# A change to a kernel

A Trainium2 kernel in Tile for eight cores. Each change is traced through the code before it is run; then its result is given, and at the end why.

## The inputs

From the reference program:

~~~python
D_MODEL = 1024
BATCH = 1
SEQ = 4096
DEPTH = 1
CHUNK = 64
EPS = 1e-6
DN_HEADS = 4
DN_HEAD_DIM = 128
DN_WIDTH = DN_HEADS * DN_HEAD_DIM
CONV_K = 4
SW_HEADS = 8
SW_KV_HEADS = 2
SW_GROUP = SW_HEADS // SW_KV_HEADS
SW_HEAD_DIM = 64
SW_WIDTH = SW_HEADS * SW_HEAD_DIM
SW_KV_WIDTH = SW_KV_HEADS * SW_HEAD_DIM
WINDOW = 128
WINDOW_CHUNKS = WINDOW // CHUNK
ROPE_THETA = 10000.0
D_MIX = DN_WIDTH + SW_WIDTH
IN_SPLITS = (DN_WIDTH, DN_WIDTH, DN_WIDTH, DN_WIDTH, DN_HEADS, DN_HEADS,
             SW_WIDTH, SW_KV_WIDTH, SW_KV_WIDTH, SW_WIDTH)
IN_COLS = int(sum(IN_SPLITS))
IN_OFFSETS = [int(o) for o in np.cumsum(IN_SPLITS)[:-1]]
kernel_name = "hybrid_gated_deltanet_swa_sink_sandwich"
_drawn_inputs = setup_float32
def setup_float32(seed: int = 0) -> dict:
    key = jax.random.key(0)
    ks = jax.random.split(key, 12)
    x = jax.random.normal(ks[0], (BATCH, SEQ, D_MODEL), jnp.float32)
    pre_norm_w = 1.0 + 0.05 * jax.random.normal(ks[1], (DEPTH, D_MODEL), jnp.float32)
    w_in = jax.random.normal(ks[2], (DEPTH, D_MODEL, IN_COLS), jnp.float32) * D_MODEL ** -0.5
    conv_w = jax.random.normal(ks[3], (DEPTH, CONV_K, 3 * DN_WIDTH), jnp.float32) * CONV_K ** -0.5
    a_init = jax.random.uniform(ks[4], (DEPTH, DN_HEADS), jnp.float32, 1.0, 16.0)
    dn_a_log = jnp.log(a_init)
    dt = jnp.exp(jax.random.uniform(ks[5], (DEPTH, DN_HEADS), jnp.float32,
                                    np.log(1e-3), np.log(1e-1)))
    dn_dt_bias = dt + jnp.log(-jnp.expm1(-dt))
    dn_out_norm_w = 1.0 + 0.05 * jax.random.normal(ks[6], (DEPTH, DN_HEAD_DIM), jnp.float32)
    sw_sinks = 0.5 * jax.random.normal(ks[7], (DEPTH, SW_HEADS), jnp.float32)
    w_out = jax.random.normal(ks[8], (DEPTH, D_MIX, D_MODEL), jnp.float32) * D_MIX ** -0.5
    post_norm_w = 1.0 + 0.05 * jax.random.normal(ks[9], (DEPTH, D_MODEL), jnp.float32)
    return {"x": x, "pre_norm_w": pre_norm_w, "w_in": w_in, "conv_w": conv_w,
            "dn_a_log": dn_a_log, "dn_dt_bias": dn_dt_bias, "dn_out_norm_w": dn_out_norm_w,
            "sw_sinks": sw_sinks, "w_out": w_out, "post_norm_w": post_norm_w}
def setup_float32(seed=0):
    import zlib
    import numpy as np
    out = dict(_drawn_inputs(seed))
    spreads = {}
    factors = {'sw_sinks': 64.0}
    for name, (base, spread) in spreads.items():
        noise = np.random.default_rng([zlib.crc32(name.encode()), seed]).standard_normal(out[name].shape)
        drawn = base * np.exp(spread * noise) if base else spread * noise
        out[name] = __import__('jax').numpy.asarray(drawn.astype(out[name].dtype))
    for name, factor in factors.items():
        out[name] = (out[name] * factor).astype(out[name].dtype)
    return out
def setup_inputs():
    return {k: jnp.asarray(v).astype(jnp.bfloat16) for k, v in setup_float32(0).items()}
~~~

## The kernel

This version passes the check below.

~~~python
from contextlib import ExitStack
import numpy as np
from concourse import bass, mybir
from concourse.replica_groups import get_cc_xor_peer_info
BF = mybir.dt.bfloat16
F32 = mybir.dt.float32
A = mybir.AluOpType
AF = mybir.ActivationFunctionType
AX = mybir.AxisListType
T = 256
NW = 2
HALO = 64
W0 = 3
D = 1024
NEG = -1.0e30
LEVELS = ((1, 2), (2, 8), (8, 32), (32, 128))
C_Q, C_K, C_V, C_ZA, C_BA, C_QB, C_KB, C_VB, C_ZB = 0, 512, 1024, 1536, 2048, 2056, 2568, 2696, 2824
ALL = [list(range(8))]
def input_shard_spec():
    return {}
def _const_f32():
    i = np.arange(128)
    tri = (i[:, None] <= i[None, :]).astype(np.float32)
    ones = np.ones((128, 128), np.float32)
    return np.concatenate([tri, ones], 1)
def _const_misc():
    i = np.arange(128)
    j, k = i[:, None], i[None, :]
    cols = [np.eye(128), np.where(j > k, NEG, 0.0)]
    for b, big in LEVELS:
        cols.append(((j // big == k // big) & (j // b < k // b)).astype(np.float32))
    rot = np.zeros((64, 64))
    for a in range(32):
        rot[a, a + 32] = -1.0
        rot[a + 32, a] = 1.0
    for g in range(2):
        dup = np.zeros((128, 128))
        dup[g * 64 + (i % 64), i] = 1.0
        r = np.zeros((128, 128))
        r[g * 64:(g + 1) * 64, :] = np.concatenate([rot.T, rot.T], 1)
        cols += [dup, r]
    rf = np.zeros((128, 128))
    rf[:64, :64] = rot.T
    rf[64:, 64:] = rot.T
    cols.append(rf)
    cols.append(np.ones((128, 128)))
    return np.concatenate(cols, 1).astype(np.float32)
def _const_trig():
    pos = np.arange(-HALO, 4096, dtype=np.float64)
    p = np.arange(128) % 32
    ang = (10000.0 ** (-p * 2.0 / 64.0))[:, None] * pos[None, :]
    return np.stack([np.cos(ang), np.sin(ang)], 1).astype(np.float32)
def kernel(tc, ins, outs):
    nc = tc.nc
    with ExitStack() as es:
        _body(tc, nc, es, ins, outs)
def _body(tc, nc, es, ins, outs):
    cst = es.enter_context(tc.sbuf_pool(name="cst", bufs=1))
    wk = es.enter_context(tc.sbuf_pool(name="wk", bufs=1))
    pools = {n: es.enter_context(tc.psum_pool(name="ps" + n, bufs=b)) for n, b in (("A", 3), ("B", 3), ("C", 2))}
    x, w_in = ins["x"], ins["w_in"]
    out = outs[0]
    ACT, DVE, POOL, SP = nc.scalar, nc.vector, nc.gpsimd, nc.sync
    clk = [0.0]
    class _Tensor:
        def _cost(self, o, rows):
            n = 1
            for d in o.shape[1:]:
                n *= d
            clk[0] += max(30.0, n * 0.52) * (4 if rows.dtype == F32 else 1)
        def matmul(self, out_, lhsT, rhs, **kw):
            self._cost(out_, lhsT)
            return nc.tensor.matmul(out_, lhsT=lhsT, rhs=rhs, **kw)
        def transpose(self, out_, in_, identity):
            self._cost(out_, in_)
            return nc.tensor.transpose(out_, in_, identity)
    PE = _Tensor()
    def ptile(shape, dt=F32, tag="A"):
        return pools[tag].tile(shape, dt, name="ps" + tag, tag="ps" + tag)
    def run(*gens):
        live = [[0.0, g_] for g_ in gens]
        for e_ in live:
            e_[0] = clk[0]
        while live:
            pick = next((e_ for e_ in live if e_[0] <= clk[0]), None)
            if pick is None:
                pick = min(live, key=lambda e_: e_[0])
                clk[0] = pick[0]
            try:
                lat = next(pick[1])
                pick[0] = clk[0] + lat
            except StopIteration:
                live.remove(pick)
    def seq(*gens):
        for g_ in gens:
            yield from g_
    flags = set()
    def wait_flag(f):
        while f not in flags:
            yield 300.0
    def set_flag(f):
        flags.add(f)
        yield 0.0
    pid = nc.partition_id()
    NC = T // 64
    groups = {"id": -1, "prev": [], "cur": [], "load": None}
    sets = {0: "natural_log_exp_and_others", 1: "silu_and_others"}
    def _after(late, early):
        tc.add_manual_dep(late.ins, early.ins.name, mybir.DependencyInfo(mybir.DependencyClass.NoSync, mybir.DependencyReason.DATA), reason="act table")
    def act(out_, in_, func, grp=0, **kw):
        G = groups
        if grp != G["id"]:
            G["id"] = grp
            G["prev"], G["cur"] = G["cur"], []
            G["load"] = ACT.preload_act_table_set(sets[grp % 2])
            for p_ in G["prev"]:
                _after(G["load"], p_)
        r_ = ACT.activation(out_, in_, func, **kw)
        _after(r_, G["load"])
        G["cur"].append(r_)
        return r_
    cur = {"g": 0}
    def lx(out_, in_, func, **kw):
        return act(out_, in_, func, grp=cur["g"], **kw)
    def load_x(w):
        t0 = w * 8 * T
        h = wk.tile([64, D], BF, name="xh", bufs=2)
        m = [wk.tile([128, D], BF, name="yo" if w else "xn", bufs=2) for _ in range(T // 128)]
        for t in range(T // 128):
            SP.dma_start(out=m[t][:], in_=x[0, bass.ds(pid * T + (t0 + t * 128), 128), :])
        if w == 0:
            SP.dma_start(out=h[:], in_=x[0, bass.ds((pid * T + (4096 - HALO)) % 4096, HALO), :])
        else:
            SP.dma_start(out=h[:], in_=x[0, bass.ds(pid * T + (t0 - HALO), HALO), :])
        return h, m
    xt = {0: load_x(0)}
    t_f = nc.inline_tensor(_const_f32(), name="c_f32")
    t_m = nc.inline_tensor(_const_misc(), name="c_misc")
    t_t = nc.inline_tensor(_const_trig(), name="c_trig")
    first = np.zeros((8, 128, 1), np.float32)
    first[1:] = 1.0
    t_h = nc.inline_tensor(first, name="c_first")
    fm = np.zeros((8, 1, 128), np.float32)
    fm[0, 0, :64] = NEG
    t_fm = nc.inline_tensor(fm, name="c_fm")
    W = cst.tile([128, 8, 3336], BF, name="W")
    wv = w_in[0].rearrange("(k p) c -> p k c", p=128)
    def load_w(c0, c1):
        SP.dma_start(out=W[:, :, c0:c1], in_=wv[:, :, c0:c1])
    load_w(C_K, C_K + 256)
    load_w(C_K + 256, C_V)
    cf = cst.tile([128, 256], F32, name="cf")
    SP.dma_start(out=cf[:], in_=t_f[:, :])
    tri, ones_f = cf[:, 0:128], cf[:, 128:256]
    nm = 12
    cm = cst.tile([128, nm, 128], BF, name="cm")
    POOL.dma_start(out=cm[:].rearrange("p a b -> p (a b)"), in_=t_m[:, :])
    ident, negm = cm[:, 0, :], cm[:, 1, :]
    lvm = [cm[:, 2 + i, :] for i in range(4)]
    dup = [(cm[:, 6 + 2 * g, :], cm[:, 7 + 2 * g, :]) for g in range(2)]
    rfull = cm[:, 10, :]
    ones_b = cm[:, 11, :]
    hm = cst.tile([64, 1], F32, name="hm")
    SP.dma_start(out=hm[:], in_=t_h[bass.ds(pid, 1), 0:64, :].rearrange("a p f -> p (a f)"))
    fmf = cst.tile([1, 128], F32, name="fmf")
    SP.dma_start(out=fmf[:], in_=t_fm[bass.ds(pid, 1), :, :].rearrange("a p f -> p (a f)"))
    fmb = cst.tile([1, 128], BF, name="fmb")
    DVE.tensor_copy(fmb[:], fmf[:])
    trig = []
    for w in range(NW):
        tb = wk.tile([128, 2, HALO + T], BF, name="trb", bufs=2)
        POOL.dma_start(out=tb[:], in_=t_t[:, :, bass.ds(pid * T + w * 8 * T, HALO + T)])
        trig.append(tb)
    vec = cst.tile([64, 128], BF, name="vec")
    DVE.memset(vec[:], 0)
    SP.dma_start(out=vec[0:8, :], in_=ins["pre_norm_w"][0, :].rearrange("(k p) -> k p", p=128))
    SP.dma_start(out=vec[8:56, :], in_=ins["conv_w"][0, :, :].rearrange("i (c p) -> (i c) p", p=128))
    SP.dma_start(out=vec[56:57, :], in_=ins["dn_out_norm_w"][:, :])
    pv = ptile([128, 64], BF)
    PE.transpose(pv[:], vec[:], ident[0:64, 0:64])
    vecT = cst.tile([128, 64], F32, name="vecT")
    DVE.tensor_copy(vecT[:], pv[:])
    wpre, cw, wn = vecT[:, 0:8], vecT[:, 8:56], vecT[:, 56:57]
    sk = cst.tile([128, 4], BF, name="sk")
    for hh in range(2):
        SP.dma_start(out=sk[hh * 64:(hh + 1) * 64, :], in_=ins["sw_sinks"][0:1, :].rearrange("a (p h) -> a p h", h=2)[0, :, hh].partition_broadcast(64))
    ab = cst.tile([128, 8], BF, name="ab")
    SP.dma_start(out=ab[:, 0:4], in_=ins["dn_a_log"][0, :].partition_broadcast(128))
    SP.dma_start(out=ab[:, 4:8], in_=ins["dn_dt_bias"][0, :].partition_broadcast(128))
    sink = cst.tile([128, 4], F32, name="sink")
    DVE.tensor_copy(sink[:], sk[:])
    dtb = cst.tile([128, 4], F32, name="dtb")
    DVE.tensor_copy(dtb[:], ab[:, 4:8])
    nea = cst.tile([128, 4], F32, name="nea")
    act(nea[:], ab[:, 0:4], AF.Exp, grp=0)
    DVE.tensor_scalar(out=nea[:], in0=nea[:], scalar1=-1.0, scalar2=None, op0=A.mult)
    epc = cst.tile([128, 4], F32, name="epc")
    DVE.memset(epc[:, 0:1], 1e-6)
    DVE.memset(epc[:, 1:2], 1.28e-10)
    DVE.memset(epc[:, 2:3], 1.0)
    eps6, epso, one = epc[:, 0:1], epc[:, 1:2], epc[:, 2:3]
    xt[1] = load_x(1)
    for c0, c1 in ((C_Q, C_K), (C_V, C_ZA), (C_BA, C_BA + 8), (C_ZA, C_BA), (C_ZB, 3336), (C_QB, C_ZB)):
        load_w(c0, c1)
    wpost = cst.tile([128, D], BF, name="wpost")
    SP.dma_start(out=wpost[:], in_=ins["post_norm_w"][0, :].partition_broadcast(128))
    ev = cst.tile([128, 9, 1024], BF, name="ev")
    DVE.memset(ev[:, 0, 0:512], 0)
    qbd = [cst.tile([128, NC, 2, 64], BF, name=f"qbd{i}") for i in range(2)]
    for t_ in qbd:
        DVE.memset(t_[:], 0)
    diag = cst.tile([128, 12, 4, 128], BF, name="diag")
    for ct in (4, 5, 6, 7, 0, 1, 2, 3, 8, 9, 10, 11):
        POOL.tensor_tensor(out=diag[:, ct], in0=ident.unsqueeze(1).to_broadcast([128, 4, 128]),
                           in1=cw.rearrange("p (i c) -> p c i", c=12)[:, ct, :].unsqueeze(2).to_broadcast([128, 4, 128]), op=A.mult)
    def rstd_of(ss, np_, scale):
        l = wk.tile([128, 1], F32, name="rl", bufs=4)
        lx(l[0:np_, :], ss, AF.Ln, scale=scale, bias=eps6[0:np_, :])
        r = wk.tile([128, 1], F32, name="rr", bufs=4)
        lx(r[0:np_, :], l[0:np_, :], AF.Exp, scale=-0.5)
        return r
    st = [dict() for _ in range(NW)]
    def front_x(w):
        S = st[w]
        hT = wk.tile([128, 8, HALO + T], BF, name="hT", bufs=2)
        S["hT"] = hT
        h, m = xt[w]
        for src, np_, off in tuple((m[t][:], 128, HALO + t * 128) for t in range(T // 128)) + ((h[:], 64, 0),):
            junk = wk.tile([128, D], BF, name="snd")
            ss = wk.tile([128, 1], F32, name="ss", bufs=4)
            ACT.activation(junk[0:np_, :], src, AF.Square, accum_out=ss[0:np_, :])
            r = rstd_of(ss[0:np_, :], np_, 1.0 / D)
            if off == 0 and w == 0:
                DVE.tensor_scalar(out=r[0:64, :], in0=r[0:64, :], scalar1=hm[:], scalar2=None, op0=A.mult)
            DVE.tensor_scalar(out=src, in0=src, scalar1=r[0:np_, :], scalar2=None, op0=A.mult)
            p = ptile([128, 8, 128], BF)
            for k in range(8):
                PE.transpose(p[:, k, 0:np_], src[:, k * 128:(k + 1) * 128], ident[0:np_, 0:np_])
            DVE.tensor_tensor(out=hT[:, :, off:off + np_], in0=p[:, :, 0:np_], in1=wpre.unsqueeze(2).to_broadcast([128, 8, np_]), op=A.mult)
    def proj(hT, c0, lo, n, tag="B"):
        p = ptile([128, 512], F32, tag)
        for k in range(8):
            PE.matmul(p[:, 0:n], lhsT=W[:, k, c0:c0 + 128], rhs=hT[:, k, lo:lo + n], start=(k == 0), stop=(k == 7))
        return p
    def front_dn(w, raw):
        S = st[w]
        hT = S["hT"]
        KQ = wk.tile([128, 4, 2, T], BF, name="KQ", bufs=2)
        VT = wk.tile([128, 4, T], BF, name="VT", bufs=2)
        S["KQ"], S["VT"] = KQ, VT
        def conv(item):
            ct, kind, h, xs = item
            pc = ptile([128, 512], F32, "C")
            for i in range(4):
                PE.matmul(pc[:, 0:T], lhsT=diag[:, ct, i, :], rhs=xs[:, i:i + T], start=(i == 0), stop=(i == 3))
            dst = VT[:, h, :] if kind == 2 else KQ[:, h, kind, :]
            if raw:
                (DVE.tensor_copy if h % 2 else ACT.copy)(dst, pc[:, 0:T])
            else:
                lx(dst, pc[:, 0:T], AF.Silu)
        pend = []
        for c0, kind in ((C_K, 0), (C_Q, 1), (C_V, 2)):
            for h in range(4):
                p = proj(hT, c0 + h * 128, HALO - 3, T + 3)
                xs = wk.tile([128, T + 4], BF, name="xs", bufs=3)
                (ACT.copy if h % 2 else DVE.tensor_copy)(xs[:, 0:T + 3], p[:, 0:T + 3])
                pend.append(((c0 + h * 128) // 128, kind, h, xs))
                if len(pend) > 1:
                    conv(pend.pop(0))
                yield 0.0
        conv(pend.pop(0))
        yield 0.0
    def silu_dn(w):
        S = st[w]
        for h in range(4):
            kq = S["KQ"][:, h].rearrange("p a t -> p (a t)")
            lx(kq, kq, AF.Silu)
            yield 700.0
        for h in range(0, 4, 2):
            vt = S["VT"][:, h:h + 2, :]
            lx(vt, vt, AF.Silu)
            yield 700.0
    def front_z(w):
        S = st[w]
        hT = S["hT"]
        za = wk.tile([128, 4, T], BF, name="za", bufs=2)
        zb = wk.tile([128, 4, T], BF, name="zb", bufs=2)
        S["za"], S["zb"] = za, zb
        for c0, z in ((C_ZA, za), (C_ZB, zb)):
            for h in range(4):
                p = proj(hT, c0 + h * 128, HALO, T)
                lx(z[:, h, :], p[:, 0:T], AF.Silu)
                yield 0.0
    def front_sw(w, tag):
        S = st[w]
        hT, tb = S["hT"], trig[w]
        n = HALO + T
        p = proj(hT, C_KB, 0, n, tag)
        kc = wk.tile([128, 2, HALO + T], BF, name="kc", bufs=1)
        for cs in range(2):
            DVE.tensor_tensor(out=kc[:, cs, :], in0=p[:, 0:n], in1=tb[:, cs, :], op=A.mult)
        yield 0.0
        vb = wk.tile([128, NC, 128], BF, name="vb", bufs=2)
        S["vb"] = vb
        p = ptile([128, 512], F32, tag)
        for c in range(NC):
            for k in range(8):
                PE.matmul(p[:, c * 128:(c + 1) * 128], lhsT=hT[:, k, c * 64:c * 64 + 128], rhs=W[:, k, C_VB:C_VB + 128], start=(k == 0), stop=(k == 7))
        ACT.copy(vb[:].rearrange("p c d -> p (c d)"), p[:])
        yield 0.0
        kr = wk.tile([128, 2, HALO + T], BF, name="kr", bufs=2)
        S["kr"] = kr
        for g in range(2):
            d, r = dup[g]
            p = ptile([128, 512], F32, tag)
            PE.matmul(p[:, 0:n], lhsT=d, rhs=kc[:, 0, :], start=True, stop=False)
            PE.matmul(p[:, 0:n], lhsT=r, rhs=kc[:, 1, :], start=False, stop=True)
            ACT.copy(kr[:, g, :], p[:, 0:n])
            yield 0.0
        S["ob"] = wk.tile([128, 4, T], BF, name="ob", bufs=2)
        flags.add(("sw", w))
    def swa_lane(w, lane):
        yield from wait_flag(("sw", w))
        S = st[w]
        hT, tb, kr, vb, zb, ob = S["hT"], trig[w], S["kr"], S["vb"], S["zb"], S["ob"]
        tag = "BC"[lane]
        R = 1800.0
        for p4 in (lane, lane + 2):
            g = p4 // 2
            p = proj(hT, C_QB + p4 * 128, HALO, T, tag)
            qc = wk.tile([128, 2, T], BF, name="qc", bufs=2)
            for cs in range(2):
                DVE.tensor_tensor(out=qc[:, cs, :], in0=p[:, 0:T], in1=tb[:, cs, HALO:HALO + T], op=A.mult)
            yield R
            p2 = ptile([128, T], F32, tag)
            PE.matmul(p2[:], lhsT=ident, rhs=qc[:, 0, :], start=True, stop=False)
            PE.matmul(p2[:], lhsT=rfull, rhs=qc[:, 1, :], start=False, stop=True)
            qb_ = qbd[lane]
            for hh in range(2):
                sl = slice(hh * 64, hh * 64 + 64)
                ACT.copy(qb_[sl, :, hh, :], p2[sl].rearrange("p (c t) -> p c t", t=64))
            yield R
            ps = ptile([128, NC, 128], F32, tag)
            for c in range(NC):
                firstc = w == 0 and c == 0
                PE.matmul(ps[:, c, :], lhsT=qb_[:, c].rearrange("p h t -> p (h t)"), rhs=kr[:, g, c * 64:c * 64 + 128], start=True, stop=not firstc)
                if firstc:
                    PE.matmul(ps[:, c, :], lhsT=ones_b[0:1, :], rhs=fmb[:], start=False, stop=True)
            mx = wk.tile([128, NC], F32, name="mx", bufs=2)
            DVE.tensor_reduce(out=mx[:], in_=ps[:], op=A.max, axis=AX.X)
            skc = sink[:, p4:p4 + 1].to_broadcast([128, NC])
            nmx = wk.tile([128, NC], F32, name="nmx", bufs=2)
            DVE.scalar_tensor_tensor(out=nmx[:], in0=mx[:], scalar=0.125, in1=skc, op0=A.mult, op1=A.max)
            DVE.tensor_scalar(out=nmx[:], in0=nmx[:], scalar1=-1.0, scalar2=None, op0=A.mult)
            yield 600.0
            pe = wk.tile([128, NC, 128], BF, name="pe", bufs=2)
            sm = wk.tile([128, NC], F32, name="sm", bufs=2)
            for c in range(NC):
                lx(pe[:, c, :], ps[:, c, :], AF.Exp, scale=0.125, bias=nmx[:, c:c + 1], accum_out=sm[:, c:c + 1])
            es_ = wk.tile([128, NC], F32, name="es_", bufs=2)
            lx(es_[:], nmx[:], AF.Exp, bias=sink[:, p4:p4 + 1])
            yield 600.0
            DVE.tensor_tensor(out=es_[:], in0=es_[:], in1=sm[:], op=A.add)
            ri = wk.tile([128, NC], F32, name="ri", bufs=2)
            DVE.reciprocal(ri[:], es_[:])
            POOL.tensor_tensor(out=pe[:], in0=pe[:], in1=ri[:].unsqueeze(2).to_broadcast([128, NC, 128]), op=A.mult)
            yield 3000.0
            pt = ptile([128, NC, 2, 64], BF, tag)
            for c in range(NC):
                PE.transpose(pt[:, c].rearrange("p h t -> p (h t)"), pe[:, c, :], ident)
            pT = wk.tile([128, NC, 2, 64], BF, name="pT", bufs=2)
            ACT.copy(pT[:].rearrange("p a h t -> p (a h t)"), pt[:].rearrange("p a h t -> p (a h t)"))
            yield R
            for hh in range(2):
                po = ptile([128, NC, 64], F32, tag)
                sl = slice(hh * 64, hh * 64 + 64)
                for c in range(NC):
                    PE.matmul(po[sl, c, :], lhsT=vb[:, c, g * 64:(g + 1) * 64], rhs=pT[:, c, hh, :], start=True, stop=True)
                DVE.tensor_tensor(out=ob[sl, p4, :].rearrange("p (c t) -> p c t", t=64), in0=po[sl], in1=zb[sl, p4, :].rearrange("p (c t) -> p c t", t=64), op=A.mult)
            yield 0.0
    NU = T // 128
    NT = 4 * NU
    def dn_gates(w):
        S = st[w]
        hT, KQ = S["hT"], S["KQ"]
        ksq = wk.tile([128, 4, T], BF, name="um", bufs=2)
        qsq = wk.tile([128, 4, T], BF, name="qsq", bufs=2)
        S["qsq"] = qsq
        DVE.tensor_tensor(out=ksq[:], in0=KQ[:, :, 0], in1=KQ[:, :, 0], op=A.mult)
        pm = ptile([128, 64])
        for u in range(NU):
            for k in range(8):
                PE.matmul(pm[:, u * 8:u * 8 + 8], lhsT=hT[:, k, HALO + u * 128:HALO + (u + 1) * 128], rhs=W[:, k, C_BA:C_BA + 8], start=(k == 0), stop=(k == 7))
        yield 0.0
        ps = ptile([128, 64])
        for h in range(4):
            for u in range(NU):
                PE.matmul(ps[:, h * NU + u:h * NU + u + 1], lhsT=ksq[:, h, u * 128:(u + 1) * 128], rhs=ones_b[:, 0:1], start=True, stop=True)
        z = wk.tile([128, 2, 4, NU], F32, name="z")
        pmv = pm[:, 0:8 * NU].rearrange("p (u a h) -> p a h u", u=NU, a=2)
        DVE.tensor_tensor(out=z[:, 0], in0=pmv[:, 1], in1=dtb[:].unsqueeze(2).to_broadcast([128, 4, NU]), op=A.add)
        DVE.tensor_scalar(out=z[:, 1], in0=pmv[:, 0], scalar1=-1.0, scalar2=None, op0=A.mult)
        e = wk.tile([128, 2, 4, NU], F32, name="e")
        DVE.scalar_tensor_tensor(out=e[:], in0=z[:], scalar=-1.0, in1=z[:], op0=A.mult, op1=A.max)
        lx(e[:], e[:], AF.Exp, scale=-1.0)
        lx(e[:], e[:], AF.Ln, bias=one)
        sp = wk.tile([128, 2, 4, NU], F32, name="sp")
        DVE.scalar_tensor_tensor(out=sp[:], in0=z[:], scalar=0.0, in1=e[:], op0=A.max, op1=A.add)
        g = wk.tile([128, 4, NU], F32, name="g")
        DVE.tensor_tensor(out=g[:], in0=sp[:, 0], in1=nea[:].unsqueeze(2).to_broadcast([128, 4, NU]), op=A.mult)
        ls = wk.tile([128, NT], F32, name="ls")
        lx(ls[:], ps[:, 0:NT], AF.Ln, bias=eps6)
        lc = wk.tile([128, NT], F32, name="lc")
        DVE.tensor_tensor(out=lc[:], in0=sp[:, 1].rearrange("p h u -> p (h u)"), in1=ls[:], op=A.add)
        vs = wk.tile([128, NT], F32, name="vs")
        lx(vs[:], ls[:], AF.Exp, scale=0.5)
        yield 3500.0
        pg = ptile([128, 64])
        gf = g[:].rearrange("p h u -> p (h u)")
        PE.matmul(pg[:, 0:NT], lhsT=tri, rhs=gf, start=True, stop=True)
        PE.matmul(pg[:, 32:32 + NT], lhsT=ones_f, rhs=gf, start=True, stop=True)
        eG = wk.tile([128, NT], F32, name="eG")
        lx(eG[:], pg[:, 0:NT], AF.Exp)
        gl = wk.tile([128, NT], F32, name="gl")
        lx(gl[:], pg[:, 32:32 + NT], AF.Exp)
        bj = wk.tile([128, NT], F32, name="bj")
        DVE.tensor_tensor(out=bj[:], in0=pg[:, 0:NT], in1=lc[:], op=A.add)
        DVE.tensor_scalar(out=bj[:], in0=bj[:], scalar1=-1.0, scalar2=None, op0=A.mult)
        ct = wk.tile([128, NT], F32, name="ct")
        DVE.tensor_tensor(out=ct[:], in0=pg[:, 32:32 + NT], in1=bj[:], op=A.add)
        lx(ct[:], ct[:], AF.Exp)
        for h in range(4):
            POOL.tensor_tensor(out=qsq[:, h], in0=KQ[:, h, 1], in1=KQ[:, h, 1], op=A.mult)
        yield 0.0
        S.update(g=g, vs=vs, eG=eG, gl=gl, bj=bj, ct=ct)
    def dn_tok(w):
        S = st[w]
        KQ, VT = S["KQ"], S["VT"]
        pk = ptile([128, NT, 128], BF)
        pv_ = ptile([128, NT, 128], BF)
        for h in range(4):
            for u in range(NU):
                PE.transpose(pk[:, h * NU + u, :], KQ[:, h, 0, u * 128:(u + 1) * 128], ident)
        yield 0.0
        for h in range(4):
            for u in range(NU):
                PE.transpose(pv_[:, h * NU + u, :], VT[:, h, u * 128:(u + 1) * 128], ident)
        ke = wk.tile([128, NT, 128], BF, name="ke", bufs=1)
        kt = wk.tile([128, NT, 128], BF, name="kt")
        vp = wk.tile([128, NT, 128], BF, name="vp")
        def bc(t):
            return t[:].unsqueeze(2).to_broadcast([128, NT, 128])
        DVE.tensor_tensor(out=ke[:], in0=pk[:], in1=bc(S["eG"]), op=A.mult)
        DVE.tensor_tensor(out=kt[:], in0=pk[:], in1=bc(S["ct"]), op=A.mult)
        DVE.tensor_tensor(out=vp[:], in0=pv_[:], in1=bc(S["vs"]), op=A.mult)
        S.update(ke=ke, kt=kt, vp=vp)
        yield 0.0
    def dn_intra(w):
        S = st[w]
        KQ, g, bj = S["KQ"], S["g"], S["bj"]
        EG = wk.tile([128, NT, 128], BF, name="EG")
        DC = wk.tile([128, NT, 128], BF, name="DC", bufs=1)
        UK = wk.tile([128, NT, 128], BF, name="UK")
        UQ = wk.tile([128, NT, 128], BF, name="UQ")
        qe = EG
        S.update(UK=UK, UQ=UQ, qe=qe)
        gf = g[:].rearrange("p h u -> p (h u)")
        for q in range(NT // 4):
            pg = ptile([128, 4, 128])
            for j in range(4):
                n = q * 4 + j
                PE.matmul(pg[:, j, :], lhsT=gf[:, n:n + 1].to_broadcast([128, 128]), rhs=tri, start=(j == 0), stop=True, skip_group_check=True)
            lx(EG[:, q * 4:q * 4 + 4, :], pg[:], AF.Exp)
            yield 800.0
            PE.matmul(pg[:], lhsT=ident, rhs=negm.unsqueeze(1).to_broadcast([128, 4, 128]), start=False, stop=True, skip_group_check=True)
            for j in range(4):
                n = q * 4 + j
                lx(DC[:, n, :], pg[:, j, :], AF.Exp, bias=bj[:, n:n + 1])
            yield 0.0
        flags.add(("intra", w))
        for n2 in range(NT // 2):
            pk = ptile([128, 2, 2, 128])
            for j in range(2):
                h, u = divmod(n2 * 2 + j, NU)
                us = slice(u * 128, (u + 1) * 128)
                PE.matmul(pk[:, j], lhsT=KQ[:, h, 0, us], rhs=KQ[:, h, :, us], start=True, stop=True)
            for a, ua in enumerate((UK, UQ)):
                DVE.tensor_tensor(out=ua[:, n2 * 2:n2 * 2 + 2, :], in0=pk[:, :, a], in1=DC[:, n2 * 2:n2 * 2 + 2, :], op=A.mult)
            yield 0.0
        for h in range(4):
            DVE.tensor_tensor(out=qe[:, h * NU:(h + 1) * NU, :], in0=KQ[:, h, 1, :].rearrange("p (u t) -> p u t", t=128), in1=EG[:, h * NU:(h + 1) * NU, :], op=A.mult)
    def dn_inv(w):
        S = st[w]
        UK = S["UK"]
        V = [None] * (NT // 4)
        VTr = [None] * (NT // 4)
        Um = []
        def mkum(l):
            um = wk.tile([128, NT, 128], BF, name="um", bufs=2)
            eng = POOL if l else DVE
            eng.tensor_tensor(out=um[:], in0=UK[:], in1=lvm[l].unsqueeze(1).to_broadcast([128, NT, 128]), op=A.mult)
            Um.append(um)
        mkum(0)
        mkum(1)
        ib = ident.unsqueeze(1).to_broadcast([128, 4, 128])
        def mm4(lhs, rhs):
            p = ptile([128, 4, 128])
            for j in range(4):
                PE.matmul(p[:, j, :], lhsT=lhs(j), rhs=rhs(j), start=True, stop=True)
            return p
        def newt():
            return wk.tile([128, 4, 128], BF, name="vv", bufs=8)
        for q in range(NT // 4):
            s = slice(q * 4, q * 4 + 4)
            v = newt()
            DVE.tensor_tensor(out=v[:], in0=ib, in1=Um[0][:, s, :], op=A.subtract)
            p = mm4(lambda j: Um[0][:, q * 4 + j, :], lambda j: ident)
            vt = newt()
            DVE.tensor_tensor(out=vt[:], in0=ib, in1=p[:], op=A.subtract)
            V[q], VTr[q] = v, vt
            yield 0.0
        for l in range(1, 4):
            if l > 1:
                mkum(l)
            NQ = range(NT // 4)
            xn, zc = [None] * len(NQ), list(V)
            for q in NQ:
                p = mm4(lambda j: Um[l][:, q * 4 + j, :], lambda j: VTr[q][:, j, :])
                xn[q] = newt()
                ACT.mul(xn[q][:], p[:], -1.0)
                yield 350.0
            for _ in range(3):
                for q in NQ:
                    p = mm4(lambda j: xn[q][:, j, :], lambda j: zc[q][:, j, :])
                    zn = newt()
                    DVE.tensor_tensor(out=zn[:], in0=p[:], in1=V[q][:], op=A.add)
                    zc[q] = zn
                    yield 350.0
            for q in NQ:
                V[q] = zc[q]
                if l < 3:
                    pt = ptile([128, 4, 128], BF)
                    for j in range(4):
                        PE.transpose(pt[:, j, :], zc[q][:, j, :], ident)
                    vt = newt()
                    ACT.copy(vt[:], pt[:])
                    VTr[q] = vt
                    yield 350.0
        S["V"] = V
        kcn = []
        for q in range(NT // 4):
            p = mm4(lambda j: S["ke"][:, q * 4 + j, :], lambda j: V[q][:, j, :])
            kc = wk.tile([128, 4, 128], BF, name="kcn", bufs=2)
            ACT.mul(kc[:], p[:], -1.0)
            kcn.append(kc)
            yield 0.0
        S["kcn"] = kcn
    def dn_scan(w):
        S = st[w]
        V, kcn, vp, kt, UQ, qe, gl = (S[k] for k in ("V", "kcn", "vp", "kt", "UQ", "qe", "gl"))
        ol = wk.tile([128, 4, T], BF, name="ol", bufs=2)
        qf = wk.tile([128, 4, T], BF, name="qf", bufs=2)
        snd = wk.tile([128, 2, 4, 128], BF, name="snd")
        S.update(ol=ol, qf=qf, snd=snd)
        SP_ = [None] * 4
        for u in range(NU):
            wts = [None] * 4
            for h in range(4):
                n = h * NU + u
                q, j = divmod(n, 4)
                us = slice(u * 128, (u + 1) * 128)
                sp = SP_[h]
                pw = ptile([128, 2, 128])
                if u == 0:
                    PE.matmul(pw[:, 0, :], lhsT=V[q][:, j, :], rhs=vp[:, n, :], start=True, stop=True)
                    PE.matmul(pw[:, 1, :], lhsT=kcn[q][:, j, :], rhs=ident, start=True, stop=True)
                else:
                    PE.matmul(pw[:, 0, :], lhsT=V[q][:, j, :], rhs=vp[:, n, :], start=True, stop=False)
                    PE.matmul(pw[:, 0, :], lhsT=kcn[q][:, j, :], rhs=sp[:, 0, :], start=False, stop=True)
                    PE.matmul(pw[:, 1, :], lhsT=kcn[q][:, j, :], rhs=sp[:, 1, :], start=True, stop=True)
                wt = wk.tile([128, 2, 128], BF, name="wt", bufs=5)
                ACT.copy(wt[:], pw[:])
                wts[h] = wt
                yield 200.0
            for h in range(4):
                n = h * NU + u
                us = slice(u * 128, (u + 1) * 128)
                sp, wt = SP_[h], wts[h]
                pq = ptile([128, 2, 128])
                for a in range(2):
                    lhs = None if (u == 0 and a == 0) else (ident if u == 0 else sp[:, a, :])
                    if lhs is not None:
                        PE.matmul(pq[:, a, :], lhsT=lhs, rhs=qe[:, n, :], start=True, stop=False)
                    PE.matmul(pq[:, a, :], lhsT=wt[:, a, :], rhs=UQ[:, n, :], start=lhs is None, stop=True)
                ACT.copy(ol[:, h, us], pq[:, 0, :])
                ACT.copy(qf[:, h, us], pq[:, 1, :])
                pn = ptile([128, 2, 128])
                PE.matmul(pn[:], lhsT=kt[:, n, :], rhs=wt[:], start=True, stop=True)
                sn = wk.tile([128, 2, 128], BF, name="sn", bufs=5)
                if u == 0:
                    DVE.tensor_copy(sn[:, 0, :], pn[:, 0, :])
                    DVE.scalar_tensor_tensor(out=sn[:, 1, :], in0=ident, scalar=gl[:, n:n + 1], in1=pn[:, 1, :], op0=A.mult, op1=A.add)
                else:
                    DVE.scalar_tensor_tensor(out=sn[:], in0=sp[:], scalar=gl[:, n:n + 1], in1=pn[:], op0=A.mult, op1=A.add)
                SP_[h] = sn
                yield 200.0
        pt = ptile([128, 4, 128], BF)
        for h in range(4):
            PE.transpose(pt[:, h, :], SP_[h][:, 1, :], ident)
            POOL.tensor_copy(snd[:, 0, h, :], SP_[h][:, 0, :])
        ACT.copy(snd[:, 1], pt[:])
    def exchange(w):
        S = st[w]
        with tc.collective(replica_groups=ALL, shared_outs=[ev[:, 1:9, :]], sems=1) as cc:
            (recv,) = cc.sems
            inc = cc.remote_dma_broadcast_einops(ev[:, 1:9, :], S["snd"][:].rearrange("p a h e -> p (a h e)"), remote_sem=recv, repeat="R p f -> S p R f")
            cc.wait_inc(recv, inc, acquire=[ev[:, 1:9, :]])
    def chain(w, tag="B"):
        S = st[w]
        for r in range(8):
            p = ptile([128, 512], F32, tag)
            PE.matmul(p[:], lhsT=ident, rhs=ev[:, r + 1, 0:512], start=True, stop=True, skip_group_check=True)
            for h in range(4):
                hs = slice(h * 128, (h + 1) * 128)
                PE.matmul(p[:, hs], lhsT=ev[:, r + 1, 512 + h * 128:512 + (h + 1) * 128], rhs=ev[:, r, hs], start=False, stop=True, skip_group_check=True)
            ACT.copy(ev[:, r + 1, 0:512], p[:])
            yield 900.0
        si = wk.tile([128, 4, 128], BF, name="si")
        DVE.tensor_copy(si[:].rearrange("p h e -> p (h e)"), ev[:, bass.ds(pid, 1), 0:512].rearrange("p a f -> p (a f)"))
        if w + 1 < NW:
            POOL.tensor_copy(ev[:, 0, 0:512], ev[:, 8, 0:512])
        S["si"] = si
    def dn_out(w, tag="B"):
        S = st[w]
        ol, qf, si, za, qsq = (S[k] for k in ("ol", "qf", "si", "za", "qsq"))
        oa = wk.tile([128, 4, T], BF, name="oa")
        S["oa"] = oa
        for hp in range(2):
            hs = slice(hp * 2, hp * 2 + 2)
            p = ptile([128, 2, T], F32, tag)
            for j in range(2):
                PE.matmul(p[:, j, :], lhsT=si[:, hp * 2 + j, :], rhs=qf[:, hp * 2 + j, :], start=True, stop=True)
            o = wk.tile([128, 2, T], BF, name="o")
            DVE.tensor_tensor(out=o[:], in0=p[:], in1=ol[:, hs, :], op=A.add)
            o2 = wk.tile([128, 2, T], BF, name="o2")
            ACT.activation(o2[:], o[:], AF.Square, scale=float(128.0 ** -0.5))
            DVE.scalar_tensor_tensor(out=o2[:], in0=qsq[:, hs, :], scalar=1.28e-4, in1=o2[:], op0=A.mult, op1=A.add)
            yield 1800.0
            pr = ptile([128, 2, T], F32, tag)
            PE.matmul(pr[:], lhsT=ones_b, rhs=o2[:], start=True, stop=True)
            lx(pr[:], pr[:], AF.Ln, bias=epso)
            rs = wk.tile([128, 2, T], BF, name="rs")
            lx(rs[:], pr[:], AF.Exp, scale=-0.5)
            DVE.scalar_tensor_tensor(out=o[:], in0=o[:], scalar=wn, in1=rs[:], op0=A.mult, op1=A.mult)
            DVE.tensor_tensor(out=oa[:, hs, :], in0=o[:], in1=za[:, hs, :], op=A.mult)
            yield 0.0
    def outproj(w, tag="B"):
        S = st[w]
        oa, ob = S["oa"], S["ob"]
        for t in range(NU):
            ts_ = slice(t * 128, (t + 1) * 128)
            xr = wk.tile([128, D], BF, name="xn", bufs=2)
            ACT.dma_start(out=xr[:], in_=x[0, bass.ds(pid * T + (w * 8 * T + t * 128), 128), :])
            yo = wk.tile([128, D], BF, name="yo", bufs=2)
            ps = []
            ss = wk.tile([128, 2], F32, name="ss2", bufs=4)
            for c in range(2):
                p = ptile([128, 512], F32, tag)
                for k in range(8):
                    src = ob if k >= 4 else oa
                    PE.matmul(p[:], lhsT=src[:, k % 4, ts_], rhs=W[:, k, c * 512:(c + 1) * 512], start=(k == 0), stop=(k == 7))
                ACT.activation(yo[:, c * 512:(c + 1) * 512], p[:], AF.Square, accum_out=ss[:, c:c + 1])
                ps.append(p)
                yield 0.0
            s1 = wk.tile([128, 1], F32, name="s1", bufs=4)
            DVE.tensor_tensor(out=s1[:], in0=ss[:, 0:1], in1=ss[:, 1:2], op=A.add)
            r = rstd_of(s1[:], 128, 1.0 / D)
            for c in range(2):
                cs = slice(c * 512, (c + 1) * 512)
                DVE.scalar_tensor_tensor(out=yo[:, cs], in0=ps[c][:], scalar=r[:], in1=wpost[:, cs], op0=A.mult, op1=A.mult)
                DVE.tensor_tensor(out=yo[:, cs], in0=yo[:, cs], in1=xr[:, cs], op=A.add)
            emit_out(w, t, yo)
            yield 0.0
    eo = nc.dram_tensor("eo_land", [NW * NU, 8, 128, D], BF)
    def emit_out(w, t, yo):
        land = eo[w * NU + t]
        with tc.collective(replica_groups=ALL, shared_outs=[land], sems=1, stream="out", alternate_barrier_sems=True) as cc:
            (recv,) = cc.sems
            for arm in tc.SwitchCoreId([mybir.EngineType.Pool, mybir.EngineType.SP], n=512):
                r = arm.logical % 8
                if r:
                    pi = get_cc_xor_peer_info(arm.logical, r, node_id_4=arm.node_id_4)
                    cc.remote_dma(land[r], yo[:], remote_sem=recv, pid=pi.peer_pid, routing_id=pi.peer_routing_id, dma_engine_mask=pi.peer_dma_mask)
                else:
                    cc.wait_entry_barrier(synchronizes=[])
                    tot = sum(get_cc_xor_peer_info(arm.logical + q, q, node_id_4=arm.node_id_4).peer_dma_mask.bit_count() for q in range(1, 8))
                    cc.wait_inc(recv, tot, acquire=[land])
                    for q in range(8):
                        t0 = w * 8 * T + q * T + t * 128
                        SP.dma_start(out=out[0, t0:t0 + 128, :], in_=yo[:] if q == 0 else land[q])
    def dn_mid(w):
        yield from dn_gates(w)
        yield from dn_tok(w)
        yield from dn_intra(w)
        yield from dn_inv(w)
        yield from dn_scan(w)
        exchange(w)
    def grp(k):
        cur["g"] = k
        yield 0.0
    def tail0():
        yield 9000.0
        yield from dn_out(0, "B")
        yield from outproj(0, "B")
    front_x(0)
    front_x(1)
    cur["g"] = 1
    run(front_dn(0, False))
    cur["g"] = 2
    run(dn_mid(0), seq(front_dn(1, True), wait_flag(("intra", 0)), grp(3), silu_dn(1), front_z(0), front_z(1)))
    SP.dma_start(out=W[:, :, 0:D], in_=ins["w_out"][0].rearrange("(k p) c -> p k c", p=128))
    cur["g"] = 4
    run(chain(0, "B"))
    run(dn_mid(1), seq(front_sw(0, "B"), swa_lane(0, 0), tail0()), swa_lane(0, 1))
    run(seq(front_sw(1, "C"), swa_lane(1, 0)), swa_lane(1, 1))
    run(chain(1, "A"))
    run(dn_out(1, "A"))
    run(outproj(1, "B"))
~~~

## The check

Each version is built for the chip and then run in the instruction-level simulator with its race detector on. The run must end, and the outputs must be finite and agree with the reference within bounds. A version can fail by a data race, a semaphore race, a deadlock, NaN or inf, wrong values, a read of memory that it has not written, or a refusal by the build. The simulator fills memory that was never written with NaN and refuses most reads of bytes that still belong to an earlier tile. Tile gives a tile its slot at its first write; tiles of one tag take their slots in the order in which the code first writes them, while other ready work may be reordered; a deadlock over slots is found when the kernel is built.

## Change 1, to the kernel above

~~~diff
--- before.py
+++ after.py
@@ -630,6 +630,7 @@
         if w + 1 < NW:
             POOL.tensor_copy(ev[:, 0, 0:512], ev[:, 8, 0:512])
         S["si"] = si
+        flags.add(f"chain{w}")
     def dn_out(w, tag="B"):
         S = st[w]
         ol, qf, si, za, qsq = (S[k] for k in ("ol", "qf", "si", "za", "qsq"))
@@ -704,12 +705,16 @@
         yield from dn_intra(w)
         yield from dn_inv(w)
         yield from dn_scan(w)
+        if w:
+            yield from wait_flag(f"chain{w - 1}")
         exchange(w)
+    def delay(t):
+        yield t
     def grp(k):
         cur["g"] = k
         yield 0.0
     def tail0():
-        yield 9000.0
+        yield from wait_flag("chain0")
         yield from dn_out(0, "B")
         yield from outproj(0, "B")
     front_x(0)
@@ -720,8 +725,7 @@
     run(dn_mid(0), seq(front_dn(1, True), wait_flag(("intra", 0)), grp(3), silu_dn(1), front_z(0), front_z(1)))
     SP.dma_start(out=W[:, :, 0:D], in_=ins["w_out"][0].rearrange("(k p) c -> p k c", p=128))
     cur["g"] = 4
-    run(chain(0, "B"))
-    run(dn_mid(1), seq(front_sw(0, "B"), swa_lane(0, 0), tail0()), swa_lane(0, 1))
+    run(dn_mid(1), seq(front_sw(0, "B"), swa_lane(0, 0), tail0()), seq(delay(7000.0), chain(0, "C"), swa_lane(0, 1)))
     run(seq(front_sw(1, "C"), swa_lane(1, 0)), swa_lane(1, 1))
     run(chain(1, "A"))
     run(dn_out(1, "A"))
~~~

### Trace

1. The diff, in order.
 - `chain` gains `flags.add(f"chain{w}")` at its end: a Python-side flag, no instruction.
 - `dn_mid` gains `wait_flag(f"chain{w - 1}")` before `exchange(w)` for w = 1.
 - `delay(t)` is a new generator that yields once.
 - `tail0` waits for `"chain0"` instead of yielding 9000.
 - `run(chain(0, "B"))` goes; `chain(0, "C")` runs in the third generator of the next `run`, after `delay(7000.0)` and before `swa_lane(0, 1)`. Tag psB becomes psC; buffers `ev`, `si`.

2. Do the flag names match, and can the Python loop spin for ever? `chain(0)` adds `"chain0"`; `tail0` and `dn_mid(1)` wait for `"chain0"`. `run` raises `clk[0]` to the smallest wake time when none is ready, and each wait yields 300.0, so time advances. `delay` wakes at start+7000 or later, and then chain makes eight yields of 900. Lane 0 waits on `("sw", 0)`, set by `front_sw(0)` in its own sequence. Lane 1 waits on the same flag and sits behind chain, which waits on nothing. No cycle of flags exists.

3. `ev` order. `exchange(1)` writes `ev[:, 1:9, :]` from all cores. Chain 0 reads `ev[:, r + 1, ...]`, writes `ev[:, r + 1, 0:512]`, then copies `ev[:, 8, 0:512]` to `ev[:, 0, 0:512]`. If `exchange(1)` were traced first, chain 0 would read the second window's data. The flag is added after all these lines, so `exchange(1)` is traced after the last of them, as formerly. Remote writers are covered by the collective, which names `shared_outs=[ev[:, 1:9, :]]` and has its entry barrier; the local readers precede it in traced order. This closes on the flag line.

4. Could the `out` stream collectives now trace before `exchange(1)` on some cores only? Tracing is one Python program for all cores, so order is equal everywhere. Formerly `tail0` could also reach `emit_out(0, ...)` before or after `exchange(1)`; the streams differ. With `tail0` behind `swa_lane(0, 0)`, no data dependence of `exchange(1)` on `emit_out(0)` arises, and the order of queues is the same on every core.

5. Slots of psC (2 banks). Chain allocates `[128, 512]` F32, 2 KiB, one bank, per r: p is written by two kinds of matmul, read by `ACT.copy`, and released before the next-but-one. Who else writes psC during chain? Lane 1 comes after chain in the same generator; lane 0 uses `"BC"[0]` = B. `front_sw(0, "B")` and `tail0` use B. `dn_mid(1)` uses A. So psC belongs to chain then lane 1. Lane 1 keeps at most `ps` across a yield and one newer tile. No slot cycle.

6. psB (3 banks): `front_sw(0)`, lane 0, then `dn_out`, `outproj` in sequence; within `outproj` two tiles are live plus a third next. That sequence is unchanged, with chain removed from it.

7. Does the chain accumulation keep its first write? The identity matmul with `start=True` covers all 512 columns, then four with `start=False`. The bank is chain's slot alone, so no other group clears the bits between them; the Trainium skill's PSUM page says `first_mm` clears the bank's bits over the written quadrants.

8. SBUF tags. `si` has bufs=1: chain 0 writes, `dn_out(0)` reads; `dn_out` picks `S["si"]` when the generator begins, after `"chain0"`. `si` for w = 1 comes in a later `run`. `snd` is shared by `front_x` junk and `dn_scan`; scan 1 writes it after `exchange(0)`'s read, an order that Tile keeps. Lane tiles `qc, mx, pe, sm, pT` have bufs=2 and two lanes; lane 1 merely starts later.

9. Could lane 1's delay starve anything? `outproj(0)` reads `ob`, written by both lanes. In Python, `tail0` can begin `outproj` before lane 1 traced its parts `p4 = 1, 3`. Lane 0 runs items 0 and 2, then `tail0` continues as soon as `"chain0"` is set; lane 1 begins only then. Question: does `outproj` trace its reads of `ob[:, 1]` and `ob[:, 3]` before lane 1's writes?

10. Times. Lane 1 starts about 7000 + 8×900 = 14200 or more after the start. Each p4 yields R, R, 600, 600, 3000, R, 0: 9600; two give about 19200, so lane 1 ends near 33400. Lane 0 starts after `front_sw` (zero yields, but PE cost) and ends near 19200 plus that cost. `dn_out(0)` has two yields of 1800, 3600. So `outproj(0)` starts near 23000 plus cost, well before 33400. Formerly the lanes began together and the 9000 yield with 3600 gave cover. No flag replaces that cover.

11. Result of that order: `for k in range(8)` at k = 5 reads `ob[:, 1, ts_]` before any write is traced; at about 23000 lane 1 has finished at most p4 = 1, whose end is near 23800, and not p4 = 3. Tile sees a read with no earlier writer, so nothing orders lane 1's write ahead of it. `ob` (bufs=2, window 0) is fresh memory there: never-written bytes.

12. Forecast: the `ob[:, 3]` read in `outproj(0)` precedes its writer in traced order on the clock's own figures, and the read meets unwritten bytes. A race or NaN are the lesser alternatives.

Verdict before the run: it reads memory that it has not written, or goes out of bounds (chance of passing: 12 in 100).

### Result

The version read memory that it had not written, or went out of bounds.

~~~text
concourse.bass_interp.WorkerFailure: Worker process crashed during simulation: 1 (exit code 1), 2 (exit code 1), 3 (exit code 1), 4 (exit code 1), 5 (exit code 1), 6 (exit code 1), 7 (exit code 1), 8 (exit code 1)
Worker 1 raised RuntimeError: Attempt to read data for sbuf tensor ob_1573 (id: 191) accessed memory that's uninitialized
(The other workers' errors are in this exception's `raised`, and on stderr.)
~~~

## Trying a fix

Steps 9 to 12 found this fault: worker 1's uninitialized read of sbuf tensor `ob_1573` (id 191) is the `ob` read they predict, likely window 0's. A repair must make `outproj(0, "B")` wait until lane 1's writes are traced; a completion flag supplies that.

~~~diff
--- before.py
+++ after.py
@@ -379,4 +379,5 @@
                 DVE.tensor_tensor(out=ob[sl, p4, :].rearrange("p (c t) -> p c t", t=64), in0=po[sl], in1=zb[sl, p4, :].rearrange("p (c t) -> p c t", t=64), op=A.mult)
             yield 0.0
+        flags.add(("swa", w, lane))
     NU = T // 128
     NT = 4 * NU
@@ -717,4 +718,5 @@
         yield from wait_flag("chain0")
         yield from dn_out(0, "B")
+        yield from wait_flag(("swa", 0, 1))
         yield from outproj(0, "B")
     front_x(0)
~~~

Lane 1 sets its flag after both heads pairs are written, and lane 0 precedes `tail0` in its own sequence, so all four parts of `ob` have traced writers before `outproj(0)`. Lane 1 never waits on `tail0`, so the flags form no cycle. No tile or buffer is added. The remaining risk is a second fault hidden by the crash, such as the new order of `exchange(1)` and the `out` collectives; their streams and buffers differ, which makes that less likely than a pass. Chance of passing: 84 in 100.

The patched version passed the check.

The pass confirms that the read of `ob` without a traced writer is gone and that no second fault lay behind it in this check; the patched version was not run on a chip. The flag on lane 1 cures the fault with little added order: `dn_out(0)` may still be traced beside lane 1, and only `outproj(0)` is held back. The wait could also stand before `dn_out(0)`, at the price of that overlap.

## Why change 1 failed

Tile orders a read only behind writers already traced, and the traced order here comes from the clock in `run`. In the passing kernel both lanes began together, and `yield 9000.0` plus the two 1800.0 yields in `dn_out` gave lane 1 time to finish tracing; no flag did.

On a chip the matmul would take stale SBUF bytes into the output, because no semaphore would hold it for lane 1: harm, not run.

The trace in hindsight. The forecast was right, and steps 9 and 10 decided it. The result answers step 9's question with yes for at least one of the two columns, and the patched version, which adds only the flag and its wait, passes. Step 11's claim that k = 5 already reads before any write of column 1 is not settled, and the step itself allows that p4 = 1 had been traced by then. The times in steps 10 and 11 are estimates, since matmul cost and late wakes add to the clock. The lane yields recount to 1800 + 1800 + 600 + 600 + 3000 + 1800 = 9600, twice 19200, and the delay to 7000 + 8×900 = 14200, as written.

To carry over. When a change shifts the timing of generators that fill or read a shared tile, check for each writer that the reader either follows it in the same sequence, comes in a later `run`, or waits on a flag set after its last traced write; a fixed yield that happened to cover the old timing is not an order.
